# A change to a kernel

A Trainium2 kernel in Tile. Each change is traced through the code before it is run; then its result is given, and at the end why.

## The inputs

From the reference program:

~~~python
D_MODEL = 1024
BATCH = 1
SEQ = 256
DEPTH = 2
HEAD_DIM = 64
NSA_HEADS = 8
NSA_KV_GROUPS = 2
NSA_HPG = NSA_HEADS // NSA_KV_GROUPS
MOBA_HEADS = 8
CMP_STRIDE = 16
CMP_LEN = 2 * CMP_STRIDE
CMP_HIDDEN = 128
SEL_BLOCK = 64
SEL_TOPK = 16
WINDOW = 512
MOBA_BLOCK = 256
MOBA_TOPK = 3
Q_CHUNK = 128
ROPE_THETA = 10000.0
D_FF = -(-8 * D_MODEL // (3 * 256)) * 256
NEG = -1e30
FORCE_SCORE = 1e4
NSA_QW = NSA_HEADS * HEAD_DIM
NSA_KVW = NSA_KV_GROUPS * HEAD_DIM
NSA_GATEW = NSA_HEADS * 3
MOBA_W = MOBA_HEADS * HEAD_DIM
BRANCH_GATEW = 2 * D_MODEL
IN_SPLITS = (NSA_QW, NSA_KVW, NSA_KVW, NSA_KVW, NSA_KVW, NSA_KVW, NSA_KVW, NSA_GATEW, MOBA_W, MOBA_W, MOBA_W, BRANCH_GATEW)
IN_COLS = NSA_QW + 6 * NSA_KVW + NSA_GATEW + 3 * MOBA_W + BRANCH_GATEW
CHUNK = 64
Q_BLOCK = 128
MEM_LEN = 256
NORM_EPS = 1e-6
D_FF_2 = 2816
DIFF_HEADS = 4
DIFF_HEAD_DIM = 64
DIFF_V_DIM = 2 * DIFF_HEAD_DIM
SB_HEADS = 8
SB_HEAD_DIM = 64
A_QK_WIDTH = 2 * DIFF_HEADS * DIFF_HEAD_DIM
def setup_inputs(seed=0):
    out = dict(first_inputs(seed))
    for name, value in second_inputs(seed + 1).items():
        if name != "x":
            out[name + "_2"] = value
    return out
def setup_inputs(seed=0):
    import zlib
    import numpy as np
    out = dict(_drawn_inputs(seed))
    spreads = {}
    factors = {'norm_mix': 8.0,
     'norm_ffn': 5.013,
     'nsa_q_gain': 8.0,
     'nsa_k_gain': 8.0,
     'nsa_cmp_pe': 3.975,
     'moba_q_gain': 8.0,
     'moba_k_gain': 8.0,
     'ffn_norm_2': 3.946,
     'mix_norm_2': 3.044,
     'diff_q_norm_2': 7.067,
     'diff_k_norm_2': 7.668,
     'diff_subln_2': 7.844,
     'mla_q_norm_2': 8.0,
     'mla_kv_norm_2': 8.0,
     'mla_qk_norm_q_2': 8.0,
     'mla_qk_norm_k_2': 8.0,
     'xm_norm_2': 8.0,
     'xm_mem_norm_2': 8.0,
     'xm_q_norm_2': 8.0,
     'xm_k_norm_2': 8.0}
    for name, (base, spread) in spreads.items():
        noise = np.random.default_rng([zlib.crc32(name.encode()), seed]).standard_normal(out[name].shape)
        drawn = base * np.exp(spread * noise) if base else spread * noise
        out[name] = __import__('jax').numpy.asarray(drawn.astype(out[name].dtype))
    for name, factor in factors.items():
        out[name] = (out[name] * factor).astype(out[name].dtype)
    return out
~~~

## The kernel

This version passes the check below. Parts that the changes do not touch are left out, as marked.

~~~python
from collections import deque
from contextlib import ExitStack, nullcontext
import numpy as np
import concourse.bass as bass
import concourse.tile as tile
from concourse import mybir
from concourse.masks import make_identity
F32 = mybir.dt.float32
F32R = mybir.dt.float32r
BF16 = mybir.dt.bfloat16
I32 = mybir.dt.int32
AF = mybir.ActivationFunctionType
ALU = mybir.AluOpType
AX = mybir.AxisListType
PSUM = bass.MemoryType.PSUM
D = 1024
FF = 2816
P = 128
NEG = -1e30
EPS = 1e-6
IN_COLS = 4888
def body(tc, a, out, stop_at=None):
    nc = tc.nc
    V, S, T, G = nc.vector, nc.scalar, nc.tensor, nc.gpsimd
# ... lines 25 to 27 left out
    cp = pool("const", 1)
# ... lines 29 to 33 left out
    pp = pool("pp", 2)
    smp = pool("sm", 4)
    psp = pool("ps", 4, space=PSUM)
    def a4(name, dt=F32):
        return a4p.tile([P, 4, 256], dt, tag="a4", name=name)
    def t4(name, dt=F32):
        return t4p.tile([P, 1024], dt, tag="t4", name=name)
    def t2(name, dt=F32):
        return t2p.tile([P, 512], dt, tag="t2", name=name)
    TAGS = {"sc": "sc", "z": "sc", "yo": "yo", "later": "pt", "cmph": "yo", "cmpo": "yo", "cmpv": "yo"}
    BUFS = {"sc": 2, "pt": 2, "yo": 1, "pj": 3}
    def ps(name, tag=None):
        tag = tag or TAGS.get(name) or ("pt" if name.startswith("pt") else "pj")
        return psp.tile([P, 512], F32, tag=tag, name=name, bufs=BUFS[tag])
    def sm(n, name, dt=F32, bufs=None):
        return smp.tile([P, n], dt, tag=f"{name}{n}", name=name, bufs=bufs or (3 if n < 8 else 2 if n < 32 else 1))
    def bc(ap, axis, shape):
        return ap.unsqueeze(axis).to_broadcast(shape)
    side = deque()
    def run_side(n=1):
        for _ in range(n):
            if side:
                side.popleft()()
    gate = {"left": 0, "act": None, "dve": None}
    def gated_issue(ins):
        return tc.issue_after(ins) if gate["left"] > 0 and ins is not None else nullcontext()
    class W:
        def __init__(self, src, k, n, early=False):
            raw = rawp.tile([P, 2048], F32, tag="raw", name="raw")
            r = raw[:, : k * n].rearrange("p (k n) -> p k n", k=k)
            nc.sync.dma_start(r, src.rearrange("(k p) n -> p k n", p=P))
            self.half, self.parts = k // 2, []
            m = self.half * n
            if not early:
                wh = hlp.tile([P, 2048], F32R, tag="wh", name="wh")
                wl = hlp.tile([P, 2048], F32R, tag="wl", name="wl")
            for i in range(2):
                ks = slice(i * self.half, (i + 1) * self.half)
                if early:
                    pair = [a4("we", F32R).rearrange("p k n -> p (k n)")[:, 0:m] for _ in range(2)]
                else:
                    pair = [y[:, i * m : (i + 1) * m] for y in (wh, wl)]
                hi, lo = [y.rearrange("p (k n) -> p k n", n=n) for y in pair]
                with gated_issue(gate["act"]):
                    S.copy(hi, r[:, ks])
                with gated_issue(gate["dve"]):
                    V.tensor_sub(lo, r[:, ks], hi)
                self.parts.append((hi, lo))
            if not early:
                run_side()
                gate["left"] -= 1
        def h(self, k, sl=slice(None)):
            return self.parts[k // self.half][0][:, k % self.half, sl]
        def l(self, k, sl=slice(None)):
            return self.parts[k // self.half][1][:, k % self.half, sl]
    def drain(gen):
        for _ in gen:
            pass
    def weave(main, fill, ratio):
        due = 0.0
        for w in main:
            due += w * ratio
            while fill is not None and due > 0:
                got = next(fill, None)
                if got is None:
                    fill = None
                else:
                    due -= got
        if fill is not None:
            drain(fill)
    def chain(*gens):
        for g in gens:
            yield from g
# ... lines 107 to 110 left out
        T.matmul(o, lh, rh, start=first, stop=False)
        T.matmul(o, lh, rl, start=False, stop=False)
        T.matmul(o, ll, rh, start=False, stop=last)
    ident = cp.tile([P, P], F32, name="ident")
    make_identity(nc, ident)
    identb = cp.tile([P, P], BF16, name="identb")
    make_identity(nc, identb)
    causal = cp.tile([P, P], BF16, name="causal")
    G.memset(causal, 0.0)
    G.affine_select(out=causal, in_=causal, compare_op=ALU.is_ge, fill=NEG, base=0, pattern=[[-1, P]], channel_multiplier=1)
    chunkm = cp.tile([P, P], BF16, name="chunkm")
    G.memset(chunkm, 0.0)
    G.memset(chunkm[0:64, 64:128], NEG)
# ... lines 124 to 132 stand in the diff
    ntri = cp.tile([P, P], F32, name="ntri")
    G.memset(ntri, -1.0)
    G.affine_select(out=ntri, in_=ntri, compare_op=ALU.is_gt, fill=0.0, base=0, pattern=[[-1, P]], channel_multiplier=1)
    nones = cp.tile([P, P], F32, name="nones")
    G.memset(nones, -1.0)
    ones_f = t2("ones_f")[:, 0:P]
    G.memset(ones_f, 1.0)
    ones = cp.tile([P, P], F32R, name="ones")
# ... lines 141 to 146 stand in the diff
    def rstd1(s0, s1, rows=P):
        m, q, y = sm(1, "rm")[:rows], sm(1, "rq")[:rows], sm(1, "ry")[:rows]
        if s1 is None:
            V.tensor_scalar(m, s0, EPS, None, ALU.add)
        else:
            V.tensor_scalar(m, s0, s1, EPS, ALU.add, ALU.add)
        V.tensor_scalar(y.bitcast(I32), m.bitcast(I32), -0.5, GUESS - 2.0**23 * 13.0 / 27.0 - 2.0**31, ALU.mult, ALU.add)
        f = -ALPHA
        for _ in range(3):
# ... lines 156 to 164 left out
        for _ in range(3):
# ... lines 166 to 208 left out
    def rope_tables(name, g, off, nt, half, rows=P, tag=None, scale=None):
# ... lines 210 to 221 left out
    def head_rstd(srcs, H, d, inv):
        n = len(srcs) * H
        ss = sm(n, "hss")
# ... lines 225 to 229 left out
    def rope_apply(dst, xn, tab, t, H, half, rows=P):
        w = 2 * half
        b = t2("ropeb")[:rows, : H * w].rearrange("p (h s j) -> p h s j", h=H, s=2)
        x4 = xn.rearrange("p h (s j) -> p h s j", s=2)
        d4 = dst.rearrange("p h (s j) -> p h s j", s=2)
        V.tensor_tensor(b[:, :, 0], x4[:, :, 1], bc(tab[:, 1, t, 0], 1, [rows, H, half]), ALU.mult)
        V.tensor_tensor(b[:, :, 1], x4[:, :, 0], bc(tab[:, 1, t, 1], 1, [rows, H, half]), ALU.mult)
        c = tab[:, 0, t].rearrange("p s j -> p (s j)")
        V.tensor_tensor(dst, xn, bc(c, 1, [rows, H, w]), ALU.mult)
        V.tensor_tensor(dst, dst, b.rearrange("p h s j -> p h (s j)"), ALU.add)
# ... lines 240 to 247 stand in the diff
                self.lo = [a4("hTl", F32R) for _ in range(2)]
            xs, g, sh = self.xs, self.g, self.sh
# ... lines 250 to 263 stand in the diff
                p4 = pt.rearrange("p (k q) -> p k q", k=4)
# ... lines 265 to 270 stand in the diff
            return self.hi[k // 4][:, k % 4]
        def hl(self, k):
            return self.lo[k // 4][:, k % 4]
    def gain_tile(src):
        g = t4p.tile([P, 1024], F32, tag="modG", name="gainG", bufs=1)
        bload(g, src)
        return g
# ... lines 278 to 304 left out
    def down(hh, hl, K, src, evac, nxt, tags=("sc", "sc", "yo", "pj")):
        o = [[ps("dn", tags[2 * t + n]) for n in range(2)] for t in range(2)]
        nch = K // 2
        ws = []
        def go(c, w, t, n):
            ts = slice(t * P, (t + 1) * P)
            ns = slice(n * 512, (n + 1) * 512)
            for k in range(2):
                kk = 2 * c + k
                mm3(o[t][n], hh(kk)[:, ts], hl(kk)[:, ts], w.h(k, ns), w.l(k, ns), kk == 0, kk == K - 1)
        for c in range(nch):
            w = W(src[c * 2 * P : (c + 1) * 2 * P], 2, 1024)
            if c < nch - 2:
                for t in range(2):
                    for n in range(2):
# ... lines 320 to 333 stand in the diff
            T.transpose(pt[:, i * P : (i + 1) * P], src[:, i * P : (i + 1) * P], ident)
        p4 = pt[:, : n * P].rearrange("p (k q) -> p k q", k=n)
        S.activation(dst[:, :, t * P : (t + 1) * P], p4, AF.Copy) if scale is None else S.activation(
            dst[:, :, t * P : (t + 1) * P], p4, AF.Copy, scale=scale
        )
    def ffn(hh, hl, gsrc, usrc, dsrc, evac, pre, nxt):
        hid = []
        for j in range(11):
            cs_ = slice(j * 256, (j + 1) * 256)
            wg, wu = pre if j == 0 else (W(gsrc[:, cs_], 8, 256), W(usrc[:, cs_], 8, 256))
# ... lines 344 to 372 left out
    HALVES = ((0, 128), (128, 384))
    def scores(q, k, mask):
        o = ps("sc")
        T.matmul(o[:, 0:128], q[:, 0:128], k[:, 0:128], start=True, stop=False)
        T.matmul(o[:, 0:128], identb, mask, start=False, stop=True)
        T.matmul(o[:, 128:384], q[:, 128:256], k, start=True, stop=False)
        T.matmul(o[:, 256:384], identb, mask, start=False, stop=True)
        return o
    last_exp = [None]
# ... lines 382 to 388 stand in the diff
        V.reciprocal(r, su)
        if mul is not None:
            mul(r)
        return pr, r
    def scale_rows(pr, r, spans):
        for i, (lo, hi) in enumerate(spans):
            V.tensor_scalar(pr[:, lo:hi], pr[:, lo:hi], r[:, i : i + 1], None, ALU.mult)
    def evac(dst, src):
        S.copy(dst, src)
    def prob_T(p3):
        pt = ps("ptp")
        for b in range(3):
            T.transpose(pt[:, b * P : (b + 1) * P], p3[:, b * P : (b + 1) * P], ident)
        dst = pp.tile([P, 384], F32, tag="prT", name="prT", bufs=3)
        evac(dst, pt[:, 0:384])
        return dst
    def pv(o, v0, v1, pT, first=True, last=True):
        T.matmul(o, v0, pT[:, 0:256], start=first, stop=False)
        T.matmul(o[:, 128:256], v1, pT[:, 256:384], start=False, stop=last)
# ... lines 408 to 416 left out
    def attn64(nheads, q, k, v, mask, dst_h, dst_l):
        yo = [None]
        def s_stage(h, _):
            pr, r = softmax(scores(q(h), k(h), mask), HALVES)
            scale_rows(pr, r, HALVES)
            return pr
        def t_stage(h, pr):
            return prob_T(pr)
        def v_stage(h, pT):
            i, p = h % 2, h // 2
            if h % 4 == 0:
                yo[0] = ps("yo")
            pv(yo[0][64 * i : 64 * i + 64, (p % 2) * 256 : (p % 2) * 256 + 256], v(0, h), v(1, h), pT)
            if h % 4 == 3:
                split(dst_h(p - 1), dst_l(p - 1), yo[0].rearrange("p (k q) -> p k q", k=2))
# ... lines 432 to 442 stand in the diff
        yield 1760
    def xk_tile():
        return t4p.tile([P, 4, 256], F32, tag="acc", name="xk", bufs=1)
    def xv_tile():
        return t4p.tile([P, 2, 512], F32, tag="modS", name="xv", bufs=1)
    def mem_k(l, kT):
        hh, hl = memT[l]
        kg = sm(1, "xkg")
        nc.sync.dma_start(kg, a["xm_k_norm_2"][l].rearrange("(p o) -> p o", o=1), allow_slow_non_contiguous=True)
        o = []
        yield from projB(hh, hl, 8, a["xm_w_kv_2"][l][:, 0:512], 512, o)
        raw = copied(o)
        o3 = [x.rearrange("p (h d) -> p h d", h=4) for x in raw]
        r = head_rstd(o3, 4, 128, 1.0 / 128)
        yield LAT
        for t in range(2):
            xn = t2("xn")
            mul_heads(xn.rearrange("p (h d) -> p h d", h=4), o3[t], r[:, 4 * t : 4 * t + 4], 4, 128)
            transposed(kT, xn, 4, t, kg)
            yield 440
# ... lines 463 to 482 left out
    def ada_jobs(l, vecs):
        for v in vecs:
            state = {}
            def part(j, v=v, state=state, l=l):
                if j == 0:
                    state["acc"] = t4p.tile([P, 1024], F32, tag="acc", name="acc", bufs=1)
                    G.memset(state["acc"], 0.0)
                    nc.sync.dma_start(state["acc"][0:1], a["b_ada"][l : l + 1, v * D : (v + 1) * D])
                acc = state["acc"]
                r = t4p.tile([P, 1024], F32, tag="ar", name="ar", bufs=1)
                nc.sync.dma_start(r, ada_row(l, v, j))
                with gated_issue(gate["dve"]):
                    V.scalar_tensor_tensor(acc, r, cs[:, j : j + 1], acc, ALU.mult, ALU.add)
# ... lines 496 to 510 left out
        while (l, v) not in mod:
# ... lines 512 to 517 left out
    def ada_sum(l, v, ah, al, tag=None):
        dst, nb = mod_tile(l, v)
# ... lines 520 to 549 left out
    kT = t4p.tile([P, 4, 256], F32, tag="modg", name="xk0", bufs=1)
    vv = t4p.tile([P, 2, 512], F32, tag="t4", name="xv0")
# ... lines 552 to 558 left out
    def gated(l, v):
        def f(t, n, o):
            ns = slice(n * 512, (n + 1) * 512)
            tmp = t2("gx")
            V.tensor_tensor(tmp, o, gate_of(l, v)[:, ns], ALU.mult)
            V.tensor_tensor(x[t][:, ns], x[t][:, ns], tmp, ALU.add)
        return f
    def mix1(l):
        flush_side(l, 0)
# ... lines 568 to 574 stand in the diff
            angles()
        gv = smp.tile([P, 4, 64], F32, tag="gv", name="gv", bufs=1)
        for i, nm in enumerate(("nsa_q_gain", "nsa_k_gain", "moba_q_gain", "moba_k_gain")):
            bload(gv[:, i], a[nm][l])
        tq, tk, bq, bk = [
            rope_tables(f"r{i}", gv[:, i], 0, 2, 32, tag=f"ropet{i}", scale=(0.125 if i % 2 == 0 else None)) for i in range(4)
        ]
        tkc = rope_tables("rc", gv[:, 1], 64, 1, 32, rows=30, tag="ropetc")
        def queries(src, tab, n, res, pre=()):
# ... lines 584 to 586 left out
            o3 = [y.rearrange("p (h d) -> p h d", h=8) for y in raw]
            r = head_rstd(o3, 8, 64, 1.0 / 64)
            dst = a4(n)
            yield LAT
            for t in range(2):
                xn, q = t2("xn"), t2("qr")
# ... lines 593 to 605 left out
        qkv = {}
        cmp = {}
        drain(queries(win[:, 0:512], tq, "qa", qkv, pre))
        o1 = []
        drain(projB(hh, hl, 8, win[:, 512:1024], 512, o1))
        kvc = [t2p.tile([P, 4, 2, 64], F32, tag="t2", name="kvc") for _ in range(2)]
        vsw = pp.tile([P, 2, 256], F32, tag="vsw", name="vsw", bufs=1)
        ksr = [t2p.tile([P, 256], F32, tag="t2", name="ksr") for _ in range(2)]
# ... lines 614 to 618 left out
        drain(projB(hh, hl, 8, win[:, 1024:1304], 280, o2))
# ... lines 620 to 626 left out
        g4 = gates.rearrange("p (t h b) -> p t h b", t=2, h=8)
# ... lines 628 to 631 left out
        for t in range(2):
            xn = t2("xn")[:, 0:256].rearrange("p (h d) -> p h d", h=4)
# ... lines 634 to 642 left out
        def compress():
# ... lines 644 to 649 left out
            hid = []
            for i, nm in enumerate(("nsa_cmp_k_w1", "nsa_cmp_v_w1")):
# ... lines 652 to 655 left out
                blk = t2p.tile([P, 16, 2, 15], F32, tag="t2", name="blk")
                for g in range(2):
                    for s in range(2):
                        rows = slice(64 * s, 64 * s + 64)
                        base = pt[rows, g * 256 : (g + 1) * 256].rearrange("p (n c s) -> p s c n", s=2, c=8)[:, s]
# ... lines 661 to 677 left out
                S.activation(w, w, AF.Tanh, scale=float(np.float32(np.sqrt(2 / np.pi))))
                V.tensor_scalar(w, w, 0.5, 0.5, ALU.mult, ALU.add)
                V.tensor_tensor(w, w, u, ALU.mult)
                hid.append(w)
                yield 4500
            w2 = smp.tile([P, 2, 64], F32, tag="k128", name="w2", bufs=2)
            nc.sync.dma_start(w2[:, 0], a["nsa_cmp_k_w2"][l])
            nc.sync.dma_start(w2[:, 1], a["nsa_cmp_v_w2"][l])
            o = ps("cmpo")
# ... lines 687 to 697 stand in the diff
            rc = rstd1(kss, None, rows=30)
            V.tensor_scalar(kc, kc, rc, None, ALU.mult)
            kcr = smp.tile([30, 64], F32, tag="k64", name="kcr", bufs=3)
            rope_apply(kcr.unsqueeze(1), kc.unsqueeze(1), tkc, 0, 1, 32, rows=30)
            kcd = smp.tile([30, 2, 64], F32, tag="k128", name="kcd", bufs=2)
            S.copy(kcd, bc(kcr, 1, [30, 2, 64]))
            pt = ps("ptkc")
# ... lines 705 to 711 stand in the diff
            chain(
                queries(win[:, 1304:1816], bq, "qb", qkv),
                values(win[:, 2328:2840], "vb", qkv),
                queries(win[:, 1816:2328], bk, "kb", qkv),
            ),
            FC,
# ... lines 718 to 724 stand in the diff
            def s_stage(u, _):
                h, b = u // 2, u % 2
# ... lines 727 to 764 stand in the diff
        th = [a4("th") for _ in range(4)]
        def branch_gates(js):
            for j in js:
                w = W(win[:, 2840 + j * 256 : 2840 + (j + 1) * 256], 8, 256)
                o = ps("gbr")
                for jj in range(2):
                    f = slice(jj * P, (jj + 1) * P)
# ... lines 772 to 796 left out
        for c in range(2):
            ws = [W(a[n][l][:, c * 512 : (c + 1) * 512], 4, 512) for n in ("w_up_nsa", "w_up_moba")]
            for jj in range(2):
# ... lines 800 to 809 left out
                V.scalar_tensor_tensor(m1, th[c][:, f2], 1.0, o[0], ALU.add, ALU.mult)
                V.scalar_tensor_tensor(m2, th[2 + c][:, f2], 1.0, o[1], ALU.add, ALU.mult)
                V.tensor_tensor(m1, m1, m2, ALU.add)
                S.activation(mh[c][:, f2], m1, AF.Copy, scale=0.5)
                V.scalar_tensor_tensor(ml[c][:, f2], m1, 0.5, mh[c][:, f2], ALU.mult, ALU.subtract)
        flush_side(l, 2)
        down((lambda k: mh[k // 4][:, k % 4]), (lambda k: ml[k // 4][:, k % 4]), 8, a["w_out"][l], gated(l, 2), nxt)
    def ffn1(l):
        flush_side(l, 3)
# ... lines 819 to 825 stand in the diff
        ffn(nrm.hh, nrm.hl, wf[:, 0:FF], wf[:, FF : 2 * FF], a["w_ffn_out"][l], gated(l, 5), pre, nxt)
    def half_add(t, n, o):
        ns = slice(n * 512, (n + 1) * 512)
        V.scalar_tensor_tensor(x[t][:, ns], o, 0.5, x[t][:, ns], ALU.mult, ALU.add)
    def full_add(t, n, o):
        ns = slice(n * 512, (n + 1) * 512)
        V.tensor_tensor(x[t][:, ns], x[t][:, ns], o, ALU.add)
    def ffn2(l, i):
# ... lines 834 to 846 stand in the diff
        bload(gv[:, 1], a["diff_k_norm_2"][0])
        tq = rope_tables("dq", gv[:, 0], 96, 2, 32, tag="ropet0", scale=0.125)
        tk = rope_tables("dk", gv[:, 1], 96, 2, 32, tag="ropet1")
        sub = sm(128, "sub")
        bload(sub, a["diff_subln_2"][0])
        V.tensor_scalar(sub, sub, 0.8, None, ALU.mult)
        lv = t2("lv")[:, 0:256].rearrange("p (a d) -> p a d", a=4)
# ... lines 854 to 865 left out
        def queries(src, tab, n, res, pre=()):
# ... lines 867 to 869 left out
            o3 = [y.rearrange("p (h d) -> p h d", h=8) for y in raw]
            r = head_rstd(o3, 8, 64, 1.0 / 64)
            dst = a4(n)
            yield LAT
            for t in range(2):
                xn, q = t2("xn"), t2("qr")
# ... lines 876 to 888 left out
        def plain(src, n, scale, res):
            o = []
            yield from projB(hh, hl, 8, src, 512, o)
            dst = a4(n)
            for t in range(2):
                xn = t2("xn")
# ... lines 895 to 899 left out
        drain(queries(win[:, 0:512], tq, "qa", res, pre))
        drain(queries(win[:, 512:1024], tk, "ka", res))
        drain(values(win[:, 1024:1536], "va", res))
        yT = [[a4("yh", F32R) for _ in range(2)], [a4("yl", F32R) for _ in range(2)]]
        ods = a4("ods").rearrange("p (t k) q -> p t (k q)", t=2)
        def diff():
            qa, ka, va = res["qa"], res["ka"], res["va"]
            yo = [None]
            def s_stage(h, _):
                rows = slice(64 * (h % 2), 64 * (h % 2) + 64)
# ... lines 910 to 921 left out
            def v_stage(h, pT):
                if h % 2 == 0:
                    yo[0] = ps("yo")
                hs, c = slice(h * P, (h + 1) * P), (h % 2) * 256
                T.matmul(yo[0][:, c : c + 128], pT[:, 0:128], va[:, 0, hs], start=True, stop=True)
                T.matmul(yo[0][:, c + 128 : c + 256], pT[:, 128:256], va[:, 0, hs], start=True, stop=False)
                T.matmul(yo[0][:, c + 128 : c + 256], pT[:, 256:384], va[:, 1, hs], start=False, stop=True)
                if h % 2 == 1:
                    y4 = yo[0].rearrange("p (h t d) -> p t h d", h=2, t=2)
                    S.copy(ods[:, :, (h - 1) * P : (h + 1) * P].rearrange("p t (h d) -> p t h d", h=2), y4)
# ... lines 932 to 940 left out
        def sublayer():
            o3 = [ods[:, t].rearrange("p (h d) -> p h d", h=4) for t in range(2)]
            r = head_rstd(o3, 4, 128, 1.0 / 128)
            for t in range(2):
                xn = t2("xn")
# ... lines 946 to 956 left out
        def stick():
            qb, kb = res["qb"], res["kb"]
            yo, ws, done = [None], [], []
            def s_stage(h, _):
                rows = slice(64 * (h % 2), 64 * (h % 2) + 64)
                q, k = qb[rows, h // 2], kb[rows, h // 2]
                z = ps("z")
                T.matmul(z[:, 0:256], k[:, 0:128], q, start=True, stop=False)
# ... lines 965 to 971 stand in the diff
                    S.activation(e, z3, AF.Abs)
                S.activation(e, e, AF.Exp, scale=-1.0)
                S.activation(e, e, AF.Ln, bias=1.0)
                V.scalar_tensor_tensor(lb, z3, 0.0, e, ALU.min, ALU.subtract)
                V.scalar_tensor_tensor(e, z3, 0.0, e, ALU.max, ALU.add)
                return e, lb
            def l_stage(h, el):
                e, lb = el
                y = ps("later")
# ... lines 981 to 989 left out
            def v_stage(h, w):
                vb = res["vb"]
                p, rows = h // 2, slice(64 * (h % 2), 64 * (h % 2) + 64)
                if h % 4 == 0:
                    yo[0] = ps("yo")
                pv(yo[0][rows, (p % 2) * 256 : (p % 2) * 256 + 256], vb[:, 0, 64 * h : 64 * h + 64], vb[:, 1, 64 * h : 64 * h + 64], w)
                if h % 4 == 3:
                    split(yT[0][1][:, p - 1 : p + 1], yT[1][1][:, p - 1 : p + 1], yo[0].rearrange("p (k q) -> p k q", k=2))
            def scores_only():
                return pipelined(8, (s_stage, lambda h, el: done.append(l_stage(h, el))), (750, 850))
            def outputs():
                for h in range(8):
                    v_stage(h, done[h])
            return scores_only, outputs
        scores_only, outputs = stick()
        weave(scores_only(), chain(sublayer(), values(win[:, 2560:3072], "vb", res)), 1.5)
        xk[l], xv[l] = xk_tile(), xv_tile()
        nc.sync.dma_start(xk[l].rearrange("p k q -> p (k q)"), spill_k)
        nc.sync.dma_start(xv[l].rearrange("p t n -> p (t n)"), spill_v)
        outputs()
        down((lambda k: yT[0][k // 4][:, k % 4]), (lambda k: yT[1][k // 4][:, k % 4]), 8, a["ab_w_out_2"][0], full_add, nxt)
# ... lines 1011 to 1017 stand in the diff
        gq, gkv = gl[:, 0:512], gl[:, 512:768]
        bload(gq, a["mla_q_norm_2"][0])
        bload(gkv, a["mla_kv_norm_2"][0])
        gr = smp.tile([P, 4, 64], F32, tag="gv", name="gr", bufs=1)
        bload(gr[:, 0, 0:32], a["mla_qk_norm_q_2"][0][64:96])
        bload(gr[:, 1, 0:32], a["mla_qk_norm_k_2"][0][64:96])
        tq = rope_tables("mq", gr[:, 0, 0:32], 160, 2, 16, tag="ropet0", scale=mscale)
        tk = rope_tables("mk", gr[:, 1, 0:32], 160, 2, 16, tag="ropet1")
        gc = smp.tile([96, 2], F32, tag="gc", name="gc", bufs=1)
# ... lines 1027 to 1030 left out
        def latent(o, n, g, nm):
            ss = sm(2, "lss")
            for t in range(2):
                junk = t2p.tile([P, 512], F32, tag="junk", name="junk", bufs=1)
# ... lines 1035 to 1038 left out
            for t in range(2):
                xn = t2("xn")
# ... lines 1041 to 1048 left out
        drain(projB(hh, hl, 8, a["mla_w_dq_2"][0], 512, o, pre))
        qh, ql = latent(o, 512, gq, "cq")
        o = []
        drain(projB(hh, hl, 8, a["mla_w_dkv_2"][0], 288, o))
# ... lines 1053 to 1055 left out
        for t in range(2):
            S.copy(kr0[:, 32 * t : 32 * t + 32], o[t][:, 256:288])
            junk = t2p.tile([P, 512], F32, tag="junk", name="junk", bufs=1)
# ... lines 1059 to 1062 left out
        kT, qT = {}, {}
        vv = [a4("vv").rearrange("p k q -> p (k q)") for _ in range(2)]
        def heads_T(dst, src, t, col):
            pt = ps("pth")
            for i in range(4):
                T.transpose(pt[0:96, i * P : (i + 1) * P], src[:, i], ident)
            S.activation(dst[0:96, :, t * P : (t + 1) * P], pt[0:96].rearrange("p (k q) -> p k q", k=4), AF.Copy, scale=gc[:, col : col + 1])
        def kv_group(hg):
            w = W(a["mla_w_ukv_2"][0][:, hg * 512 : (hg + 1) * 512], 2, 512)
            o = [ps("kv") for _ in range(2)]
            for t in range(2):
                ts = slice(t * P, (t + 1) * P)
                for k in range(2):
                    mm3(o[t], kh(k)[:, ts], kl(k)[:, ts], w.h(k), w.l(k), k == 0, k == 1)
                yield 1280
            raw = [t2("kvs")[:, 0:256] for _ in range(2)]
            o3 = []
# ... lines 1080 to 1086 stand in the diff
            for t in range(2):
                sq = t2("sq")[:, 0:256].rearrange("p (h d) -> p h d", h=4)
                S.activation(sq, o3[t], AF.Square)
# ... lines 1090 to 1141 stand in the diff
        V.tensor_scalar(qg, qg, float(np.float32(128**-0.5)), None, ALU.mult)
        yT = [a4("xyh", F32R), a4("xyl", F32R)]
        qT = a4("xq")
        SP = ((0, 256), (256, 512))
        probs = {}
        o = []
        drain(projB(hh, hl, 8, a["xm_w_q_2"][l], 512, o, pre))
        o3 = [y.rearrange("p (h d) -> p h d", h=4) for y in copied(o)]
        r = head_rstd(o3, 4, 128, 1.0 / 128)
        for t in range(2):
            xn = t2("xn")
            mul_heads(xn.rearrange("p (h d) -> p h d", h=4), o3[t], r[:, 4 * t : 4 * t + 4], 4, 128)
            transposed(qT, xn, 4, t, qg)
        def s_stage(h, _):
            sc = ps("sc")
            for t in range(2):
                T.matmul(sc[:, t * 256 : (t + 1) * 256], qT[:, h, t * P : (t + 1) * P], xk[l][:, h], start=True, stop=True)
            mx, su, r = sm(4, "mx")[:, 0:2], sm(4, "su")[:, 0:2], sm(4, "rs")[:, 0:2]
            pr = t2("xp")
# ... lines 1161 to 1166 left out
        def t_stage(h, pr):
# ... lines 1168 to 1171 left out
            pT = a4("xpT").rearrange("p k q -> p (k q)")[:, 0:512]
            evac(pT, pt)
            probs[h] = pT
        fill = None
        if l not in xv:
            xv[l] = xv_tile()
            fill = mem_v(l, xv[l])
        weave(pipelined(4, (s_stage, t_stage), (860, 440)), fill, 2.0)
        for h in range(4):
            yo = ps("yo")
            for kk in range(2):
                T.matmul(yo[:, 0:256], xv[l][:, kk, h * P : (h + 1) * P], probs[h][:, kk * 256 : (kk + 1) * 256], start=(kk == 0), stop=(kk == 1))
            split(yT[0][:, h], yT[1][:, h], yo[:, 0:256])
        down((lambda k: yT[0][:, k]), (lambda k: yT[1][:, k]), 4, a["xm_w_o_2"][l], full_add, nxt)
# ... lines 1186 to 1194 stand in the diff
        except StopIteration:
            pass
    dump()
    st.close()
_INS = [
# ... lines 1200 to 1232 left out
~~~

## The check

Each version is built for the chip and then run in the instruction-level simulator with its race detector on. The run must end, and the outputs must be finite and agree with the reference within bounds. A version can fail by a data race, a semaphore race, a deadlock, NaN or inf, wrong values, a read of memory that it has not written, or a refusal by the build. The simulator fills memory that was never written with NaN and refuses most reads of bytes that still belong to an earlier tile. Tile gives a tile its slot at its first write; tiles of one tag take their slots in the order in which the code first writes them, while other ready work may be reordered; a deadlock over slots is found when the kernel is built. The race detector takes semaphore waits and drains, with what follows from them, as order. Queue order serves between TensorE's matmuls and transposes, except in the row-tile case below; on another engine it does not order a compute instruction's write after an earlier compute instruction's read, whatever the distance. It also counts as data races, when nothing orders them, two engines on one PSUM bank and 32-partition quadrant, reads included; two matmuls from different row tiles of one tiling mode into one bank and quadrant; and two Pool instructions in which different Q7 cores both read or both write the same 16 partitions, the cores being counted from each operand's start partition. A wait on an engine's compute instruction covers its earlier compute instructions. Most reads of SBUF or PSUM bytes last written under another tensor's name are refused, padding included.

## Change 1, to the kernel above

~~~diff
--- before.py
+++ after.py
@@ -124,9 +124,13 @@
     strict = cp.tile([P, P], BF16, name="strict")
     G.memset(strict, 0.0)
     G.affine_select(out=strict, in_=strict, compare_op=ALU.is_gt, fill=NEG, base=0, pattern=[[1, P]], channel_multiplier=-1)
-    cmpm = cp.tile([P, 2, 15], BF16, name="cmpm")
+    cmpm = cp.tile([P, 2, 16], BF16, name="cmpm")
     G.memset(cmpm, 0.0)
-    G.affine_select(out=cmpm, in_=cmpm, compare_op=ALU.is_ge, fill=NEG, base=-31, pattern=[[128, 2], [-16, 15]], channel_multiplier=1)
+    G.affine_select(out=cmpm, in_=cmpm, compare_op=ALU.is_ge, fill=NEG, base=-31, pattern=[[128, 2], [-16, 16]], channel_multiplier=1)
+    headm = cp.tile([P, 8], F32, name="headm")
+    G.memset(headm, 1.0)
+    G.affine_select(out=headm, in_=headm, compare_op=ALU.is_ge, fill=0.0, base=0, pattern=[[-16, 8]], channel_multiplier=1)
+    G.affine_select(out=headm, in_=headm, compare_op=ALU.is_ge, fill=0.0, base=15, pattern=[[16, 8]], channel_multiplier=-1)
     valid = cp.tile([P, 1], F32, name="valid")
     G.memset(valid, 1.0)
     G.affine_select(out=valid, in_=valid, compare_op=ALU.is_ge, fill=0.0, base=-31, pattern=[[0, 1]], channel_multiplier=1)
@@ -141,6 +145,8 @@
     V.tensor_copy(ones, ones_f)
     GUESS = 1597463007.0
     LAT = 3000
+    GN = 0
+    FL = 1.3
     SR = 1 / 1500.0
     FC, FN, FM, NG = 6.0, 0.8, 1.0, 5
     ALPHA = 2.0 ** (-13.0 / 27.0)
@@ -240,8 +246,8 @@
     def mul_heads(dst, src, r, H, d):
         V.tensor_tensor(dst, src, bc(r, 2, [P, H, d]), ALU.mult)
     class Norm:
-        def __init__(self, xs, g, sh=None, fence=True):
-            self.xs, self.g, self.sh, self.fence = xs, g, sh, fence
+        def __init__(self, xs, g, sh=None, fence=True, after=None):
+            self.xs, self.g, self.sh, self.fence, self.after = xs, g, sh, fence, after
         def part(self, t):
             if t == 0:
                 self.hi = [a4("hTh", F32R) for _ in range(2)]
@@ -250,14 +256,15 @@
             ss = sm(2, "nss")
             for j in range(2):
                 junk = t2p.tile([P, 512], F32, tag="junk", name="junk", bufs=1)
-                S.activation(junk, xs[t][:, j * 512 : (j + 1) * 512], AF.Square, scale=1.0 / 32, accum_out=ss[:, j : j + 1])
+                with tc.issue_after(self.after) if self.after is not None else nullcontext():
+                    S.activation(junk, xs[t][:, j * 512 : (j + 1) * 512], AF.Square, scale=1.0 / 32, accum_out=ss[:, j : j + 1])
             r = rstd1(ss[:, 0:1], ss[:, 1:2])
             hn = t4("hn")
             for j in range(2):
                 sl = slice(j * 512, (j + 1) * 512)
-                V.scalar_tensor_tensor(hn[:, sl], xs[t][:, sl], r, g[:, sl], ALU.mult, ALU.mult)
+                scaled = V.scalar_tensor_tensor(hn[:, sl], xs[t][:, sl], r, g[:, sl], ALU.mult, ALU.mult)
                 if sh is not None:
-                    V.tensor_tensor(hn[:, sl], hn[:, sl], sh[:, sl], ALU.add)
+                    scaled = V.tensor_tensor(hn[:, sl], hn[:, sl], sh[:, sl], ALU.add)
                 pt = ps("ptr")
                 for k in range(4):
                     T.transpose(pt[:, k * P : (k + 1) * P], hn[:, j * 512 + k * P : j * 512 + (k + 1) * P], ident)
@@ -265,6 +272,7 @@
                 ts = slice(t * P, (t + 1) * P)
                 act = S.copy(self.hi[j][:, :, ts], p4)
                 dve = V.tensor_sub(self.lo[j][:, :, ts], p4, self.hi[j][:, :, ts])
+            self.scaled = scaled.ins
             if self.fence:
                 gate.update(left=4, act=act.ins, dve=dve.ins)
         def hh(self, k):
@@ -320,14 +328,15 @@
                         go(c, w, t, n)
             else:
                 ws.append((c, w))
-        part = next(nxt) if nxt is not None else None
+        nrm = next(nxt) if nxt is not None else None
         for t in range(2):
             for n in range(2):
                 for c, w in ws:
                     go(c, w, t, n)
-                evac(t, n, o[t][n])
-            if part is not None:
-                part(t)
+                with tc.issue_after(nrm.scaled) if nrm is not None and t == 1 and n >= GN else nullcontext():
+                    evac(t, n, o[t][n])
+            if nrm is not None:
+                nrm.part(t)
     def transposed(dst, src, n, t, scale=None, rows=P):
         pt = ps("ptq")
         for i in range(n):
@@ -382,7 +391,7 @@
     def softmax(o, spans, mul=None):
         n = len(spans)
         mx, su, r = sm(4, "mx")[:, 0:n], sm(4, "su")[:, 0:n], sm(4, "rs")[:, 0:n]
-        pr = pp.tile([P, 416], F32, tag="pr", name="pr", bufs=3)
+        pr = pp.tile([P, 384], F32, tag="pr", name="pr", bufs=3)
         for i, (lo, hi) in enumerate(spans):
             V.tensor_reduce(mx[:, i : i + 1], o[:, lo:hi], AX.X, ALU.max, negate=True)
             last_exp[0] = S.activation(pr[:, lo:hi], o[:, lo:hi], AF.Exp, bias=mx[:, i : i + 1], accum_out=su[:, i : i + 1])
@@ -432,11 +441,11 @@
         return pipelined(nheads, (s_stage, t_stage, v_stage), (750, 330, 640))
     xk, xv = {}, {}
     memT = {}
-    def mem_T(l):
+    def mem_T(l, after=None):
         mem = [t4("mem") for _ in range(2)]
         for t in range(2):
             nc.sync.dma_start(mem[t], a["mem_2"][0, t * P : (t + 1) * P])
-        nrm = Norm(mem, gain_tile(a["xm_mem_norm_2"][l]), fence=False)
+        nrm = Norm(mem, gain_tile(a["xm_mem_norm_2"][l]), fence=False, after=after)
         for t in range(2):
             nrm.part(t)
         memT[l] = nrm.hh, nrm.hl
@@ -568,7 +577,7 @@
         win = a["w_in"][l]
         pre = ahead(win[:, 0:512], 512)
         nrm = Norm(x, mod[(l, 1)], mod[(l, 0)])
-        nxt = yield nrm.part
+        nxt = yield nrm
         hh, hl = nrm.hh, nrm.hl
         ada_jobs(l, [2, 4, 3])
         if l == 0:
@@ -687,11 +696,14 @@
             T.matmul(o[0:30, 0:64], hid[0], w2[:, 0], start=True, stop=True)
             kc = smp.tile([30, 64], F32, tag="k64", name="kc", bufs=3)
             S.copy(kc, o[0:30, 0:64])
-            vc = smp.tile([15, 2, 64], F32, tag="vc", name="vc", bufs=1)
+            cx = a4("cmpx").rearrange("p k n -> p (k n)")
+            vblk, pcT = cx[:, 0:512].rearrange("p (h d) -> p h d", h=8), cx[:, 512:768]
+            hv = cx[:, 768:896].rearrange("p (g r n) -> p g r n", g=2, r=4)
+            V.memset(cx[:, 768:896], 0.0)
+            V.tensor_copy(hv[:, :, :, 0:15], bc(hid[1].rearrange("p (g n) -> p g n", g=2), 2, [P, 2, 4, 15]))
             o = ps("cmpv")
-            for g in range(2):
-                T.matmul(o[0:15, g * 64 : g * 64 + 64], hid[1][:, 15 * g : 15 * g + 15], w2[:, 1], start=True, stop=True)
-            S.copy(vc, o[0:15, 0:128].rearrange("p (g d) -> p g d", g=2))
+            T.matmul(o[:, 0:64], cx[:, 768:896], w2[:, 1], start=True, stop=True)
+            V.tensor_tensor(vblk, bc(o[:, 0:64], 1, [P, 8, 64]), bc(headm, 2, [P, 8, 64]), ALU.mult)
             kq = smp.tile([30, 64], F32, tag="k64", name="kq", bufs=3)
             kss = smp.tile([30, 1], F32, tag="kcss", name="kcss", bufs=1)
             S.activation(kq, kc, AF.Square, scale=0.125, accum_out=kss)
@@ -705,7 +717,36 @@
             T.transpose(pt[:, 0:30], kcd.rearrange("p s d -> p (s d)"), ident[0:30, 0:30])
             kcT = sm(30, "kcT")
             S.copy(kcT, pt[:, 0:30])
-            cmp.update(kcT=kcT, vc=vc)
+            qa = qkv["qa"]
+            o = ps("sc")
+            T.matmul(o[:, 0:256], identb, bc(cmpm, 2, [P, 2, 8, 16]), start=True, stop=False)
+            for t in range(2):
+                for h in range(8):
+                    rows, c = slice(64 * (h % 2), 64 * (h % 2) + 64), 128 * t + 16 * h
+                    T.matmul(
+                        o[:, c : c + 15],
+                        qa[rows, h // 2, t * P : (t + 1) * P],
+                        kcT[rows, 15 * (h // 4) : 15 * (h // 4) + 15],
+                        start=False,
+                        stop=(t == 1 and h == 7),
+                    )
+            o3 = o[:, 0:256].rearrange("p (u n) -> p u n", n=16)
+            e = cx[:, 768:1024]
+            e3 = e.rearrange("p (u n) -> p u n", n=16)
+            mx, su = sm(16, "cmx"), sm(16, "csu")
+            V.tensor_reduce(mx, o3, AX.X, ALU.max)
+            V.tensor_tensor(e3, o3, bc(mx, 2, [P, 16, 16]), ALU.subtract)
+            S.activation(e, e, AF.Exp)
+            V.tensor_reduce(su, e3, AX.X, ALU.add)
+            V.reciprocal(su, su)
+            V.tensor_tensor(su.rearrange("p (t h) -> p t h", t=2), su.rearrange("p (t h) -> p t h", t=2), g4[:, :, :, 0], ALU.mult)
+            V.tensor_tensor(e3, e3, bc(su, 2, [P, 16, 16]), ALU.mult)
+            yield LAT
+            pt = ps("ptpc")
+            for t in range(2):
+                T.transpose(pt[:, t * P : (t + 1) * P], e[:, t * P : (t + 1) * P], ident)
+            S.copy(pcT, pt[:, 0:256])
+            cmp.update(vblk=vblk, pcT=pcT)
             yield 600
         weave(
             compress(),
@@ -718,7 +759,6 @@
         )
         yTa = [a4("yah", F32R), a4("yal", F32R)]
         yTb = [a4("ybh", F32R), a4("ybl", F32R)]
-        CSP = HALVES + ((384, 399), (400, 415))
         def nsa():
             qa = qkv["qa"]
             yo = [None]
@@ -727,38 +767,24 @@
                 g, rows = h // 4, slice(64 * (h % 2), 64 * (h % 2) + 64)
                 q = qa[rows, h // 2]
                 o = scores(q, ksw[rows, 2 * b + g], causal)
-                if b == 1:
-                    for t in range(2):
-                        cs_ = slice(384 + 16 * t, 399 + 16 * t)
-                        T.matmul(o[:, cs_], q[:, t * P : (t + 1) * P], cmp["kcT"][rows, 15 * g : 15 * g + 15], start=True, stop=False)
-                        T.matmul(o[:, cs_], identb, cmpm[:, t], start=False, stop=True)
                 def gate(r):
-                    V.tensor_tensor(r[:, 0:2], r[:, 0:2], g4[:, :, h, 1 + b], ALU.mult)
-                    if b == 1:
-                        V.tensor_tensor(r[:, 2:4], r[:, 2:4], g4[:, :, h, 0], ALU.mult)
-                sp = CSP if b else HALVES
-                pr, r = softmax(o, sp, gate)
-                scale_rows(pr, r, sp)
+                    V.tensor_tensor(r, r, g4[:, :, h, 1 + b], ALU.mult)
+                pr, r = softmax(o, HALVES, gate)
+                scale_rows(pr, r, HALVES)
                 return pr
             def t_stage(u, pr):
-                pT, pcT = prob_T(pr), None
-                if u % 2:
-                    pt = ps("ptpc")
-                    for t in range(2):
-                        T.transpose(pt[0:15, t * P : (t + 1) * P], pr[:, 384 + 16 * t : 399 + 16 * t], ident)
-                    pcT = pp.tile([15, 256], F32, tag="prT", name="pcT", bufs=3)
-                    evac(pcT, pt[0:15, 0:256])
-                return pT, pcT
-            def v_stage(u, st_):
+                return prob_T(pr)
+            def v_stage(u, pT):
                 h, b = u // 2, u % 2
                 g, p, rows = h // 4, h // 2, slice(64 * (h % 2), 64 * (h % 2) + 64)
                 if u % 8 == 0:
                     yo[0] = ps("yo")
                 yy = yo[0][rows, (p % 2) * 256 : (p % 2) * 256 + 256]
                 v = lambda t: vsw[:, t, 128 * b + 64 * g : 128 * b + 64 * g + 64]
-                pv(yy, v(0), v(1), st_[0], first=(b == 0), last=False)
-                if b == 1:
-                    T.matmul(yy, cmp["vc"][:, g], st_[1], start=False, stop=True)
+                pv(yy, v(0), v(1), pT, first=(b == 0), last=False)
+                if u % 4 == 3:
+                    pair = yo[0][:, (p % 2) * 256 : (p % 2) * 256 + 256]
+                    T.matmul(pair, cmp["vblk"][:, h - 1 : h + 1].rearrange("p h d -> p (h d)"), cmp["pcT"], start=False, stop=True)
                 if u % 8 == 7:
                     split(yTa[0][:, p - 1 : p + 1], yTa[1][:, p - 1 : p + 1], yo[0].rearrange("p (k q) -> p k q", k=2))
             return pipelined(16, (s_stage, t_stage, v_stage), (850, 440, 850))
@@ -819,7 +845,7 @@
         wf = a["w_ffn_in"][l]
         pre = [W(wf[:, c : c + 256], 8, 256, early=True) for c in (0, FF)]
         nrm = Norm(x, mod[(l, 4)], mod[(l, 3)])
-        nxt = yield nrm.part
+        nxt = yield nrm
         ada_jobs(l, [5])
         if l == 0:
             ada_jobs(1, [1, 0])
@@ -834,13 +860,13 @@
         g, u = a["ffn_w_gate_2"][l, i], a["ffn_w_up_2"][l, i]
         pre = [W(w[:, 0:256], 8, 256, early=True) for w in (g, u)]
         nrm = Norm(x, gain_tile(a["ffn_norm_2"][l, i]))
-        nxt = yield nrm.part
+        nxt = yield nrm
         ffn(nrm.hh, nrm.hl, g, u, a["ffn_w_down_2"][l, i], half_add, pre, nxt)
     def diff_stick(l):
         win = a["ab_w_in_2"][0]
         pre = ahead(win[:, 0:512], 512)
         nrm = Norm(x, gain_tile(a["mix_norm_2"][l]))
-        nxt = yield nrm.part
+        nxt = yield nrm
         hh, hl = nrm.hh, nrm.hl
         gv = smp.tile([P, 4, 64], F32, tag="gv", name="gv", bufs=1)
         bload(gv[:, 0], a["diff_q_norm_2"][0])
@@ -965,7 +991,7 @@
                 T.matmul(z[:, 0:128], identb, strict, start=False, stop=True)
                 T.matmul(z[:, 256:384], k[:, 128:256], q[:, 128:256], start=True, stop=False)
                 T.matmul(z[:, 256:384], identb, strict, start=False, stop=True)
-                e = pp.tile([P, 416], F32, tag="pr", name="sbe", bufs=3)[:, 0:384]
+                e = pp.tile([P, 384], F32, tag="pr", name="sbe", bufs=3)[:, 0:384]
                 lb = t2("lb")[:, 0:384]
                 z3 = z[:, 0:384]
                 with tc.issue_after(pre.ins):
@@ -1011,7 +1037,7 @@
     def mla(l):
         pre = ahead(a["mla_w_dq_2"][0], 512)
         nrm = Norm(x, gain_tile(a["mix_norm_2"][l]))
-        nxt = yield nrm.part
+        nxt = yield nrm
         hh, hl = nrm.hh, nrm.hl
         mscale = float(np.float32(96**-0.5))
         gl = t4p.tile([P, 1024], F32, tag="modg", name="gl", bufs=1)
@@ -1080,7 +1106,7 @@
             for t in range(2):
                 o4 = o[t].rearrange("p (h d) -> p h d", h=4)
                 r4 = raw[t].rearrange("p (h d) -> p h d", h=4)
-                S.copy(r4, o4[:, :, 0:64])
+                kq["last"] = S.copy(r4, o4[:, :, 0:64])
                 S.copy(vv[t].rearrange("p (h d) -> p h d", h=16)[:, 4 * hg : 4 * hg + 4], o4[:, :, 64:128])
                 o3.append(r4)
             ss = sm(8, "mss")
@@ -1090,52 +1116,79 @@
                 V.tensor_reduce(ss[:, 4 * t : 4 * t + 4], sq, AX.X, ALU.add)
                 V.tensor_scalar(ss[:, 4 * t : 4 * t + 4], ss[:, 4 * t : 4 * t + 4], krs[:, t : t + 1], None, ALU.add)
             r = rstd(ss, 8, 1.0 / 96)
-            kT[hg] = a4("kT")
-            yield LAT
+            kns = []
             for t in range(2):
                 kn = t2("kn")[:, 0:384].rearrange("p (h d) -> p h d", h=4)
                 rt = r[:, 4 * t : 4 * t + 4]
                 mul_heads(kn[:, :, 0:64], o3[t], rt, 4, 64)
                 V.tensor_tensor(kn[:, :, 64:96], bc(kr[:, 32 * t : 32 * t + 32], 1, [P, 4, 32]), bc(rt, 2, [P, 4, 32]), ALU.mult)
-                heads_T(kT[hg], kn, t, 1)
-                yield 440
+                kns.append(kn)
+            kq[("k", hg)] = kns
         def q_group(hg):
             o = []
             yield from projB(qh, ql, 4, a["mla_w_uq_2"][0][:, hg * 384 : (hg + 1) * 384], 384, o)
             o3 = [y.rearrange("p (h d) -> p h d", h=4) for y in copied(o, 384)]
             r = head_rstd(o3, 4, 96, 1.0 / 96)
-            qT[hg] = a4("qT")
-            yield LAT
-            for t in range(2):
-                xn, q = t2("xn")[:, 0:384].rearrange("p (h d) -> p h d", h=4), t2("qr")[:, 0:128].rearrange("p (h d) -> p h d", h=4)
-                mul_heads(xn, o3[t], r[:, 4 * t : 4 * t + 4], 4, 96)
-                rope_apply(q, xn[:, :, 64:96], tq, t, 4, 16)
-                V.tensor_copy(xn[:, :, 64:96], q)
-                heads_T(qT[hg], xn, t, 0)
+            for t in range(2):
+                q = t2("qr")[:, 0:128].rearrange("p (h d) -> p h d", h=4)
+                mul_heads(o3[t], o3[t], r[:, 4 * t : 4 * t + 4], 4, 96)
+                rope_apply(q, o3[t][:, :, 64:96], tq, t, 4, 16)
+                V.tensor_copy(o3[t][:, :, 64:96], q)
+            kq[("q", hg)] = o3
+        def turned(which, hg):
+            dst = a4(which + "T")
+            for t in range(2):
+                heads_T(dst, kq[(which, hg)][t], t, 0 if which == "q" else 1)
                 yield 440
-        yT = [[a4("yh", F32R) for _ in range(2)], [a4("yl", F32R) for _ in range(2)]]
+            heads[(which, hg)] = dst
+        kq, heads, yT = {}, {}, {}
+        def ahead_of(hg):
+            if hg + 1 < 4:
+                yield from q_group(hg + 1)
+            yield from turned("q", hg)
+            if hg + 1 < 4:
+                yield from kv_group(hg + 1)
+            yield from turned("k", hg)
+        def fill():
+            for hg in range(1, 4):
+                yield from ahead_of(hg)
+            xk[l] = xk_tile()
+            yield from mem_T(l, kq["last"].ins)
+            yield from mem_k(l, xk[l])
         drain(q_group(0))
         drain(kv_group(0))
-        for hg in range(4):
-            main = attn64(
-                4,
-                lambda h, hg=hg: qT[hg][0:96, h],
-                lambda h, hg=hg: kT[hg][0:96, h],
-                lambda t, h: vv[t][:, 256 * hg + 64 * h : 256 * hg + 64 * h + 64],
+        drain(ahead_of(0))
+        filler = fill()
+        def need(hg):
+            while ("k", hg) not in heads:
+                next(filler)
+            return hg
+        def q_of(h):
+            return heads[("q", need(h // 4))][0:96, h % 4]
+        def dst(part):
+            def f(p):
+                if p // 4 not in yT:
+                    yT[p // 4] = a4("yh", F32R), a4("yl", F32R)
+                return yT[p // 4][part][:, p % 4 : p % 4 + 2]
+            return f
+        weave(
+            attn64(
+                16,
+                q_of,
+                lambda h: heads[("k", h // 4)][0:96, h % 4],
+                lambda t, h: vv[t][:, 64 * h : 64 * h + 64],
                 chunkm,
-                lambda p: yT[0][hg // 2][:, 2 * (hg % 2) : 2 * (hg % 2) + 2],
-                lambda p: yT[1][hg // 2][:, 2 * (hg % 2) : 2 * (hg % 2) + 2],
-            )
-            if hg < 3:
-                weave(main, chain(kv_group(hg + 1), q_group(hg + 1)), 1.2)
-            else:
-                xk[l] = xk_tile()
-                weave(main, chain(mem_T(l), mem_k(l, xk[l])), 1.7)
-        down((lambda k: yT[0][k // 4][:, k % 4]), (lambda k: yT[1][k // 4][:, k % 4]), 8, a["mla_w_o_2"][0], full_add, nxt)
+                dst(0),
+                dst(1),
+            ),
+            filler,
+            FL,
+        )
+        down((lambda k: yT[k // 4][0][:, k % 4]), (lambda k: yT[k // 4][1][:, k % 4]), 8, a["mla_w_o_2"][0], full_add, nxt)
     def cross(l):
         pre = ahead(a["xm_w_q_2"][l], 512)
         nrm = Norm(x, gain_tile(a["xm_norm_2"][l]))
-        nxt = yield nrm.part
+        nxt = yield nrm
         hh, hl = nrm.hh, nrm.hl
         qg = sm(1, "xqg")
         nc.sync.dma_start(qg, a["xm_q_norm_2"][l].rearrange("(p o) -> p o", o=1), allow_slow_non_contiguous=True)
@@ -1186,9 +1239,9 @@
     phases = [f(l) for l in range(2) for f in (mix1, ffn1)]
     for l in range(2):
         phases += [ffn2(l, 0), (diff_stick if l == 0 else mla)(l), cross(l), ffn2(l, 1)]
-    part = next(phases[0])
-    part(0)
-    part(1)
+    first = next(phases[0])
+    first.part(0)
+    first.part(1)
     for cur, nxt in zip(phases, phases[1:] + [None]):
         try:
             cur.send(nxt)
~~~

### Trace

**Step 1. Hunks in order.**
1. `cmpm` widens to [P,2,16] bf16; new constant `headm` [P,8] fp32, three Pool instructions.
2. Constants `GN = 0`, `FL = 1.3`.
3. `Norm` gains `after` and `scaled`; `issue_after` around the Square.
4. `down` receives the `Norm` object; both `t == 1` evacuations are queued behind `nrm.scaled`.
5. `pr` and `sbe` shrink from 416 to 384 columns, tag "pr".
6. `mem_T(l, after)`; every phase yields `nrm`.
7. `compress`: tile `cx` (tag "a4") holds `vblk` 0:512, `pcT` 512:768, `hv` 768:896, `e` 768:1024; a new score group in `ps("sc")`, a softmax over 16-wide slots, transposes through "pt".
8. `nsa`: compressed spans removed; one 128-partition matmul `pair` into "yo" at `u % 4 == 3`.
9. `mla`: `kn` and `o3` ("t2") stay live until `turned`; one 16-head `attn64`; "a4" tiles `yh`, `yl` made late.
10. Driver calls `first.part`.

**Step 2. Constants.** `headm` keeps 1 where p − 16h ≥ 0 and 15 + 16h − p ≥ 0, so partitions 16h..16h+15 belong to head h. `cmpm` keeps 0 where p + 128t − 16n − 31 ≥ 0. At n = 15 the largest value is 127 + 128 − 240 − 31 = −16, so the pad slot is always NEG. All Pool operands are SBUF, start at partition 0, and each core stays on its own 16 partitions.

**Step 3. `down` and `issue_after`.** Is `nrm.scaled` set before use? `nrm.part(0)` runs at the end of t = 0 and sets it; the first use is at t = 1. `scaled` is a VectorE instruction reading `x[0]`, written by the t = 0 evacuations. It needs `hn` and `rstd1`, none of which depends on the t = 1 evacuation of `x[1]`. `ps("ptr")` uses tag "pt", while `o` holds "sc", "sc", "yo", "pj". The edge points forward in trace order and forms no cycle.

**Step 4. `vblk`.** `V.memset(cx[:, 768:896], 0.0)` writes all 128 columns, then the copy fills 15 of each 16. Column 64g + 16r + n equals 16h + n with h = 4g + r. The matmul has K = 128, M = 128, N = 64 and writes `o[:, 0:64]` on all partitions. `tensor_tensor` has one PSUM input and one SBUF input, which is legal. Row 16h + n of `vblk[:, h]` is the compressed value, other rows are zero.

**Step 5. Score group, values.** `T.matmul(o[:, 0:256], identb, bc(cmpm, 2, [P, 2, 8, 16]), start=True, ...)` clears the bank's bits and sets columns 0:256. The 16 later matmuls accumulate on c..c+15: (t0,h0) c = 0, (t0,h7) c = 112, (t1,h7) c = 240..255. Column 255 keeps NEG. For rows p < 31 at t = 0 all slots round to the same NEG, exp(0) = 1, sum 16, finite. The old code also gave a uniform row there and multiplied by the same `g4[..., 0]`; the line applying `valid` is left out. Before this step `e[:, 896:1024]` is unwritten; the subtract writes all 256 columns ahead of the Exp.

**Step 6. Score group, row tiles.** The loop reads:

`rows, c = slice(64 * (h % 2), 64 * (h % 2) + 64), 128 * t + 16 * h`
`T.matmul(o[:, c : c + 15], qa[rows, h // 2, ...], kcT[rows, ...], start=False, ...)`

- h = 0: operands on partitions 0:64, output columns 0:15, partitions 0:128.
- h = 1: operands on 64:128, columns 16:31, same bank.
- h = 4: partitions 0:64, columns 64:79; h = 5: 64:128, columns 80:95.
- t = 1, h = 6 and 7: 0:64 then 64:128, columns 224:239 and 240:255.

The Trainium skill, page "TensorE: Matmul & The Clock Gate", states that the row position of a tile follows the start partition of `lhsT` and `rhs`. Consecutive matmuls therefore alternate between row tile 0 and row tile 64, both with K = 64, M = 128: one tiling mode. All write the single tile `o`, one bank, all four quadrants. The Trainium skill, page "PSUM — Partial Sum Buffer", states that different row tiles cannot use one bank at the same time, that software must order them, and that disjoint columns do not avoid a collision.

Does anything order h = 0 before h = 1? Both are TensorE instructions, which Tile leaves in queue order only, and the check does not accept queue order across row tiles. Their inputs `qa` and `kcT` are ready before h = 0, so h = 1 carries no new wait. No other engine touches `o` until `V.tensor_reduce(mx, o3, ...)` after all sixteen. No drain stands between them. The removed code differed: each unit `u` took its own `ps("sc")` and used one `rows` value within it. The pair is an unordered conflict on one bank and quadrant on every schedule: a data race, in `mix1` of layer 0.

**Step 7. `pair` matmul.** At u = 0, h = 0, `start=True` writes partitions 0:64, columns 0:256; u = 2, h = 1 does the same for 64:128, clearing only its own quadrants. At u = 3 `pair` has `vblk[:, 0:2]` as [128,128] and `pcT` as [128,256], adding onto set bits. At u = 4 the `start=True` for columns 256:512 clears bits of 0:256 after that group ended; data remains for `split` at u = 7. `pcT` row 16h + n matches `vblk`, and the pad row meets a zero. All have K = 128, so no row tiles arise. The sums are right.

**Step 8. Slots.** `cx` holds one more "a4" slot through `nsa`. In `mla`, `ahead_of(0)` keeps `kq[("q",0)]`, `kq[("k",0)]` and `kq[("q",1)]` live in "t2" beside temporaries. `ps("sc")` in `compress` takes one of two free slots, and is released by its readers. The pool sizes (lines 29 to 33) are left out, so a slot deadlock at build can be neither shown nor excluded.

**Step 9. `mla` indices.** `need(hg)` advances `filler` until `heads[("k", hg)]` exists; `q_of(h)` is evaluated before `k(h)`. It is called from `main`, outside the generator. `dst_h(p - 1)` gives p = 0, 2, 4, 6, so `yT[0]` slots 0:2, 2:4 and `yT[1]` likewise. `vv[t][:, 64h:64h+64]` for group hg is written by `kv_group(hg)`, traced in `ahead_of(hg - 1)`, before use. `kq` is bound before `kv_group(0)` first runs. `kq["last"]` is the ScalarE copy of group 3, earlier than the Square queued behind it.

**Step 10. Weighing.** Steps 2 to 5, 7 and 9 close. A build failure over "t2" or "a4" slots would come earlier, but is only possible and rests on unseen sizes. The conflict of step 6 follows from printed lines and is certain once the run reaches `compress`. The forecast is a data race: matmuls from row tiles 0 and 64 writing the same "sc" bank unordered.

Verdict before the run: it fails with a data race (chance of passing: 7 in 100).

### Result

The version failed with a data race.

~~~text
PsumBankConflict: PSUM bank conflict (core 0): PE WRITE(sc_1423) and the earlier PE WRITE(sc_1423) both use PSUM bank 5, partitions 0-31, and nothing orders them: the earlier instruction is PE instruction #633 and engine PE is only synchronized with PE instructions through #632. PSUM collision: two Tensor Engine matmuls from different row tiles (stationary operands at SBUF partitions 0 and 64, tiling mode 64x128) write the same PSUM bank quadrant (partitions 0-127 and 0-127) without ordering. The PE array runs different row tiles of one tiling mode concurrently; on trn2 this is NRT error 1004 (PSUM_COLLISION) at 4 or more fp32 columns per matmul and silently wrong sums at 1-2 columns.
Prior Instruction I-1425 :  PE Matmult wait:S[Activation_49]>=127 out=[dt.float32@sc_1423_set:[[512, 128], [1, 15]]] in=[dt.float32@kcT_1421_set:[[30, 64], [1, 15]], dt.float32@qa_708_set:[[1024, 64], [1, 128]]] start_tensor_calc=False stop_tensor_calc=False tile_size=(64, 128) tile_position=(0, 0) 
Current Instruction I-1426 :  PE Matmult out=[dt.float32@sc_1423_set+16:[[512, 128], [1, 15]]] in=[dt.float32@kcT_1421_set+1920:[[30, 64], [1, 15]], dt.float32@qa_708_set+65536:[[1024, 64], [1, 128]]] start_tensor_calc=False stop_tensor_calc=False tile_size=(64, 128) tile_position=(64, 0) 
~~~

## Trying a fix

Step 6 found this fault. I-1425 (#633) is h = 0, tile_position (0, 0), columns 0:15 of `sc_1423`; I-1426 is h = 1, (64, 0), columns 16:31; both are in bank 5. Zero-padding `kcT` per head pair makes every score matmul full-array, with no row tiles.

~~~diff
--- before.py
+++ after.py
@@ -716,18 +716,22 @@
             pt = ps("ptkc")
             T.transpose(pt[:, 0:30], kcd.rearrange("p s d -> p (s d)"), ident[0:30, 0:30])
-            kcT = sm(30, "kcT")
-            S.copy(kcT, pt[:, 0:30])
+            kcT = sm(64, "kcT")
+            V.memset(kcT, 0.0)
+            k4 = kcT.rearrange("p (g r n) -> p g r n", g=2, r=2)
+            for s in range(2):
+                rows = slice(64 * s, 64 * s + 64)
+                S.copy(k4[rows, :, s, 0:15], pt[rows, 0:30].rearrange("p (g n) -> p g n", g=2))
             qa = qkv["qa"]
             o = ps("sc")
             T.matmul(o[:, 0:256], identb, bc(cmpm, 2, [P, 2, 8, 16]), start=True, stop=False)
             for t in range(2):
-                for h in range(8):
-                    rows, c = slice(64 * (h % 2), 64 * (h % 2) + 64), 128 * t + 16 * h
+                for p in range(4):
+                    c = 128 * t + 32 * p
                     T.matmul(
-                        o[:, c : c + 15],
-                        qa[rows, h // 2, t * P : (t + 1) * P],
-                        kcT[rows, 15 * (h // 4) : 15 * (h // 4) + 15],
+                        o[:, c : c + 32],
+                        qa[:, p, t * P : (t + 1) * P],
+                        kcT[:, 32 * (p // 2) : 32 * (p // 2) + 32],
                         start=False,
-                        stop=(t == 1 and h == 7),
+                        stop=(t == 1 and p == 3),
                     )
             o3 = o[:, 0:256].rearrange("p (u n) -> p u n", n=16)
~~~

Eight K = 128 matmuls replace sixteen K = 64 ones, so queue order suffices. Head h = 2p + s still lands at 16h; the other head's rows and column 15 meet zeros, so pads keep NEG. `kcT` grows by 34 fp32 columns, while `pr` and `vc` gave up more space. The failing version built, so its slots resolved. A later race or wrong value hidden by this fault is the main risk; a pass is likely. Chance of passing: 86 in 100.

The patched version passed the check.

The run confirms that the score group and all that follows pass; it was not run on a chip, and it tests no part of the patch alone. The patch cures the fault: every score matmul of `compress` now spans all 128 rows, so queue order suffices, and no wait is added between them. It gives up running even and odd heads on separate row tiles, spends half of each K on zeros, and adds a memset and a second copy for `kcT`.

## Why change 1 failed

The rule comes from the message and from the Trainium skill, page "PSUM — Partial Sum Buffer": row tiles of one tiling mode run concurrently and must not write one bank and quadrant unordered. The removed code was protected because each `scores` call took its own `ps("sc")` and used one `rows` value.

A chip would be harmed: with 15 fp32 columns per matmul, message and page both give error 1004.

The trace in hindsight. Step 6 decided it.

Step 5 is false in "(t1,h7) c = 240..255" and "c..c+15": the slice `c : c + 15` covers 15 columns, 240..254. Step 6's "240:255" is right. Step 5 also misnames the unwritten range as `e[:, 896:1024]`: `e` has 256 columns, and the range is `cx[:, 896:1024]`, that is `e[:, 128:256]`. Step 3 says that `scaled` reads `x[0]`. That does not hold where `sh` is given (`mix1`, `ffn1`): there `scaled` is the add of `hn` and `sh`, and it depends on `x[0]` only through `hn`. Step 9's "traced in `ahead_of(hg - 1)`" holds for groups 1 to 3 only; group 0 is written by the `drain(kv_group(0))` that comes first. None of these slips touches the verdict.

Step 5 rested on left-out lines for `valid`, and step 8 on left-out pool sizes. The build got through, so step 8's slot deadlock did not occur. The patched version keeps the lines of steps 2 to 4, 7 and 9, and the simulator found no fault in them. No second fault showed.

When a change gathers matmuls with K of 64 or less into one PSUM bank, check the start partition of each one's operands: if they lie in different row tiles of one tiling mode (here 0 and 64) and the outputs share a 32-partition quadrant, each row tile needs its own PSUM tile or something that orders the writes, such as a wait, even with disjoint columns, unless zero-padding to K = 128 removes the row tiles.
